# A change to a kernel

A Trainium2 kernel in Tile for eight cores. Each change is traced through the code before it is run; then its result is given, and at the end why.

## The inputs

From the reference program:

~~~python
D_MODEL = 1024
BATCH = 1
SEQ = 256
DEPTH = 1
GRID_W = 64
CTX_LEN = 256
W_CONV = 1024
CONV_K = 31
W_LRU = 1024
LRU_HEADS = 8
LRU_HEAD_DIM = W_LRU // LRU_HEADS
LRU_CONV_K = 4
LRU_C = 8.0
N_GROUPS = 4
EXPERTS_PER_GROUP = 4
N_EXPERTS = N_GROUPS * EXPERTS_PER_GROUP
TOP_K_IN_GROUP = 2
D_EXPERT = 512
EPS = 1e-6
SPLITS = (W_CONV, 2 * W_CONV, 2 * W_CONV + W_LRU, 2 * W_CONV + 2 * W_LRU, 2 * W_CONV + 2 * W_LRU + D_MODEL)
REC0 = 2 * W_CONV + W_LRU
REC1 = 2 * W_CONV + 2 * W_LRU
IN_COLS = 2 * W_CONV + 2 * W_LRU + 2 * D_MODEL
kernel_name = "hybrid_conformer_rglru_hmoe_prefix_block"
~~~

The reference program's inputs, by name, type and shape, before any split over the cores:

~~~text
x: bfloat16 [1, 256, 1024]
c: bfloat16 [1, 1024]
ctx: bfloat16 [1, 256, 1024]
c_ctx: bfloat16 [1024]
w_ada: bfloat16 [1, 1024, 6144]
b_ada: bfloat16 [1, 6144]
g_mix: bfloat16 [1, 1024]
w_in: bfloat16 [1, 1024, 6144]
b_in: bfloat16 [1, 6144]
conv_w: bfloat16 [1, 31, 1024]
conv_b: bfloat16 [1, 1024]
ln_g: bfloat16 [1, 1024]
ln_b: bfloat16 [1, 1024]
w_pa: bfloat16 [1, 1024, 1024]
lru_conv_w: bfloat16 [1, 4, 1024]
lru_conv_b: bfloat16 [1, 1024]
w_r_f: bfloat16 [1, 8, 128, 128]
b_r_f: bfloat16 [1, 8, 128]
w_i_f: bfloat16 [1, 8, 128, 128]
b_i_f: bfloat16 [1, 8, 128]
lam_f: bfloat16 [1, 1024]
w_r_b: bfloat16 [1, 8, 128, 128]
b_r_b: bfloat16 [1, 8, 128]
w_i_b: bfloat16 [1, 8, 128, 128]
b_i_b: bfloat16 [1, 8, 128]
lam_b: bfloat16 [1, 1024]
w_pb: bfloat16 [1, 1024, 1024]
w_o: bfloat16 [1, 1024, 1024]
g_ffn: bfloat16 [1, 1024]
w_grp: bfloat16 [1, 1024, 4]
b_grp: bfloat16 [1, 4]
w_er: bfloat16 [1, 1024, 16]
b_er: bfloat16 [1, 16]
w_gate: bfloat16 [1, 16, 1024, 512]
w_up: bfloat16 [1, 16, 1024, 512]
w_down: bfloat16 [1, 16, 512, 1024]
g_final: bfloat16 [1024]
~~~

## The kernel

This version passes the check below.

~~~python
from concourse import mybir
import concourse.bass as bass
DT = mybir.dt
F32, F16, BF16 = DT.float32, DT.float16, DT.bfloat16
ACT = mybir.ActivationFunctionType
OP = mybir.AluOpType
AX = mybir.AxisListType
ALL = ("core_a", "core_b", "hbm")
G8 = [list(range(8))]
C = 96
EPS = 1e-6
TAPS = 31
def input_shard_spec():
    own = {
        "conv_w": (None, None, ALL),
        "conv_b": (None, ALL),
        "ln_g": (None, ALL),
        "ln_b": (None, ALL),
        "w_pa": (None, None, ALL),
        "lru_conv_w": (None, None, ALL),
        "lru_conv_b": (None, ALL),
        "lam_f": (None, ALL),
        "lam_b": (None, ALL),
        "w_pb": (None, None, ALL),
        "w_o": (None, None, ALL),
        "w_grp": (None, ALL, None),
        "w_er": (None, ALL, None),
        "w_gate": (None, ALL, None, None),
        "w_up": (None, ALL, None, None),
        "w_down": (None, ALL, None, None),
    }
    for s in ("r", "i"):
        for d in ("f", "b"):
            own[f"w_{s}_{d}"] = (None, ALL, None, None)
            own[f"b_{s}_{d}"] = (None, ALL, None)
    return own
def kernel(tc, ins, outs):
    with tc.sbuf_pool(name="sb", bufs=1) as sb, tc.psum_pool(name="ps", bufs=8) as pp:
        with tc.manual_schedule():
            build(tc, ins, outs[0], sb, pp)
def build(tc, ins, out, sb, pp):
    nc = tc.nc
    V, S, T, PL = nc.vector, nc.scalar, nc.tensor, nc.gpsimd
    def t(shape, dt, name, tag=None):
        return sb.tile(shape, dt, name=name, tag=tag or name)
    def bank(name, shape=(128, 512), dt=F32):
        return pp.tile(list(shape), dt, name=name, tag="bank")
    def load(dst, src, after=None, q=nc.sync):
        d = q.dma_start(out=dst, in_=src)
        if after is not None:
            tc.add_manual_dep(d.ins, after.ins.name, mybir.DependencyInfo(mybir.DependencyClass.Sync, mybir.DependencyReason.DATA), reason="keeps the queues free for the exchange")
        return d
    cc_sb = t([128, 2, 8], BF16, "cc_sb")
    pr1 = t([56, 128], BF16, "pr1")
    prA = t([42, 128], BF16, "prA")
    lamc = t([128, 2], BF16, "lamc")
    prC = t([4, 128], BF16, "prC")
    xin = t([128, 4, 1024], BF16, "xin")
    dact = t([128, 4], F32, "dact")
    eps_t = t([128, 1], F32, "eps_t")
    wm = t([128, 512], F16, "wm")
    V.memset(eps_t[:], EPS)
    V.memset(wm[:], 0.0)
    for i, n in enumerate(("lam_f", "lam_b")):
        load(lamc[:, i:i + 1], ins[n][0].rearrange("(p o) -> p o", o=1), q=PL)
    load(cc_sb[:, 0, :], ins["c"][0].rearrange("(p k) -> p k", k=8))
    load(cc_sb[:, 1, :], ins["c_ctx"][:].rearrange("(p k) -> p k", k=8), q=S)
    S.activation(dact[:, 0:1], eps_t[:], ACT.Tanh)
    def load_x(b, q=nc.sync, after=None):
        load(xin[:, b, :], (ins["ctx"] if b < 2 else ins["x"])[0, (b % 2) * 128:(b % 2) * 128 + 128, :], after, q)
    load_x(0, S)
    pid = nc.partition_id()
    wada = ins["w_ada"][0].rearrange("(p k) c -> p k c", k=8)
    wa1 = t([128, 8, 256], BF16, "wa1")
    load(pr1[0:48, :], ins["b_ada"][0].rearrange("(r c) -> r c", c=128), q=S)
    load(prA[35:36, :], ins["lru_conv_b"][:], q=S)
    load(prA[36:42, :], ins["b_in"][0].rearrange("(j c) -> j c", j=6)[:, bass.ds(pid * 128, 128)], q=S)
    load_x(2)
    load_x(3)
    load(wa1[:], wada[:, :, bass.ds(pid * 256, 256)])
    win = ins["w_in"][0].rearrange("(k p) c -> p k c", p=128)
    w_in = [t([128, 8, 128], BF16, f"win{j}") for j in range(6)]
    wa2 = t([128, 8, 512], BF16, "wa2")
    pr3 = t([19, 128], BF16, "pr3")
    xo = t([128, 2, 128], BF16, "xo")
    wr16 = t([128, 20], BF16, "wr16")
    br = t([1, 20], BF16, "br")
    wg_lru = t([128, 4, 128], BF16, "wg_lru")
    wp = {n: t([128, 8, 128], BF16, n) for n in ("w_pb", "w_pa", "w_o")}
    wgt = [t([128, 8, 512], BF16, f"w_gate{e}") for e in range(2)]
    wup = [t([128, 8, 512], BF16, f"w_up{e}") for e in range(2)]
    wdn = [t([128, 4, 1024], BF16, f"wdn{e}") for e in range(2)]
    def load_win(j, after=None):
        load(w_in[j][:], win[:, :, bass.ds(pid * 128 + j * 1024, 128)], after)
    def load_expert(n, e, after=None, ks=(0, 8)):
        w = {"w_gate": wgt, "w_up": wup, "w_down": wdn}[n][e]
        nk = w.shape[1]
        k0, k1 = ks[0], min(ks[1], nk)
        load(w[:, k0:k1, :], ins[n][0, e].rearrange("(k p) f -> p k f", p=128)[:, k0:k1, :], after)
    a1r = t([128, 8, 4], F32, "a1r")
    a2r = t([128, 8, 4], F32, "a2r")
    lbr = t([128, 8, 20], F32, "lbr")
    st2r = t([128, 8, 4], F32, "st2r")
    y_h = [t([128, 8, 128], F16, f"y_all{b}") for b in range(2)]
    s_h = [t([128, 8, 128], F16, f"s_all{b}") for b in range(2)]
    m_h = [t([128, 8, 128], F16, f"m_all{b}") for b in range(2)]
    st5r = t([128, 8, 42], F32, "st5r")
    xs_all = t([128, 8, 256], F16, "xs_all")
    xres = t([128, 8, 32], F16, "xres")
    r6 = [t([128, 8, 128], F16, f"r6{h}") for h in range(2)]
    r6b = t([128, 8, 256], F16, "r6b")
    jr = t([128, 8, 4], F32, "jr")
    o_q = [t([128, 8, 256], BF16, f"o{q}") for q in range(4)]
    dsts = [a1r, a2r, lbr, st2r, *y_h, *s_h, *m_h, st5r, xs_all, xres, *r6, r6b, jr, *o_q]
    with tc.collective(replica_groups=G8, shared_outs=[d[:] for d in dsts], sems=len(dsts)) as cc:
        sem = {id(d): s for d, s in zip(dsts, cc.sems)}
        def gather(dst, src, a2a=False, rows=(0, 128), by_channel=False):
            kw = dict(rearrange="R p S f -> S p R f") if a2a else dict(repeat="R p f -> S p R f")
            if by_channel:
                kw = dict(repeat="R (a k) f -> S (R a) k f", sizes={"k": 8})
            d = dst[rows[0]:rows[1]]
            inc = cc.remote_dma_broadcast_einops(d, src, remote_sem=sem[id(dst)], **kw)
            cc.wait_inc(sem[id(dst)], inc, acquire=[d])
        ones32 = t([128, 128], F32, "ones32")
        V.memset(ones32[:], 1.0)
        id32 = t([128, 128], F32, "id32")
        PL.memset(id32[:], 0.0)
        PL.affine_select(out=id32[:], in_=id32[:], compare_op=OP.not_equal, fill=1.0, base=0, pattern=[[-1, 128]], channel_multiplier=1)
        load(pr1[48:56, :], ins["g_mix"][0].rearrange("(r c) -> r c", c=128), q=PL)
        load(prA[0:31, :], ins["conv_w"][0], q=PL)
        load(prA[31:35, :], ins["lru_conv_w"][0], q=PL)
        for i, n in enumerate(("b_r_f", "b_i_f", "b_r_b", "b_i_b")):
            load(prC[i:i + 1, :], ins[n][0], q=PL)
        cf = t([128, 2, 8], F32, "cf")
        V.tensor_scalar(cf[:], cc_sb[:], scalar1=0.5, scalar2=None, op0=OP.mult)
        id16 = t([128, 128], F16, "id16")
        V.tensor_copy(id16[:], id32[:])
        idb = t([128, 128], BF16, "idb")
        V.tensor_copy(idb[:], id32[:])
        ones16 = t([128, 128], F16, "ones16")
        V.memset(ones16[:], 1.0)
        inv16 = t([128, 1], F16, "inv16")
        V.memset(inv16[:], 1.0 / 1024)
        mhalf = t([128, 4], F32, "mhalf")
        V.memset(mhalf[:], -0.5)
        quarter = t([128, 1], F32, "quarter")
        V.memset(quarter[:], 0.25)
        xrp = t([128, 2, 259], F16, "xrp")
        V.memset(xrp[:, :, 0:2], 0.0)
        V.memset(xrp[:, :, 258:259], 0.0)
        zp = t([128, 4, 94], F16, "zp")
        V.memset(zp[:, :, 0:15], 0.0)
        V.memset(zp[:, :, 79:94], 0.0)
        wbank = bank("wbank")
        def warm(n):
            for _ in range(n):
                T.matmul(wbank[:], wm[:, 0:128], wm[:], start=True, stop=True)
        cth = t([128, 2, 8], F32, "cth")
        S.activation(cth[:], cf[:], ACT.Tanh)
        sc16 = t([128, 8, 2], F16, "sc16")
        V.scalar_tensor_tensor(sc16[:].rearrange("p k v -> p v k"), cth[:], 1.0, cf[:], op0=OP.add, op1=OP.mult)
        ss = t([128, 6], F32, "ss")
        rs = t([128, 4], F32, "rs")
        vs = t([128, 4], F32, "vs")
        dr = t([128, 4, 128], F16, "dr")
        junk = t([128, 2, 1024], F16, "junk")
        def sq_act(b, lo, hi, col):
            S.activation(junk[:, 0, lo:hi], xin[:, b, lo:hi], ACT.Square, accum_out=ss[:, col:col + 1])
        def sq_dve(b, lo, hi, col):
            return V.scalar_tensor_tensor(junk[:, 1, lo:hi], xin[:, b, lo:hi], 1.0, xin[:, b, lo:hi], op0=OP.mult, op1=OP.mult, accum_out=ss[:, col:col + 1])
        lab = t([128, 2], F32, "lab")
        S.activation(lab[:], lamc[:], ACT.Abs)
        lex = t([128, 2], F32, "lex")
        ex = S.activation(lex[:], lab[:], ACT.Exp, scale=-1.0)
        lln = t([128, 2], F32, "lln")
        S.activation(lln[:], lex[:], ACT.Ln, bias=ones32[:, 0:1])
        sq_act(3, 0, 512, 2)
        S.activation(dact[:, 2:3], lln[:, 0:1], ACT.Tanh)
        warm(13)
        load_x(1, after=ex)
        load_win(3, sq_dve(0, 0, 1024, 0))
        lmx = t([128, 2], F32, "lmx")
        V.tensor_scalar(lmx[:], lamc[:], scalar1=-1.0, scalar2=0.0, op0=OP.mult, op1=OP.max)
        sq_dve(2, 0, 1024, 1)
        sp = t([128, 2], F32, "sp")
        V.tensor_add(sp[:], lmx[:], lln[:])
        sq_dve(3, 512, 1024, 4)
        pa1 = bank("pa1")
        for b in range(2):
            for k in range(8):
                e1 = T.matmul(pa1[:, 2 * b:2 * b + 2], wa1[:, k, b * 128:b * 128 + 128], sc16[:, k, :], start=(k == 0), stop=(k == 7))
        a1s = t([128, 4], F32, "a1s")
        V.tensor_copy(a1s[:], pa1[:, 0:4])
        gather(a1r, a1s[:])
        for j in (1, 0):
            load_win(j, e1)
        for i, n in enumerate(("w_r_f", "w_i_f", "w_r_b", "w_i_b")):
            load(wg_lru[:, i, :], ins[n][0, 0])
        load_win(2)
        load(pr3[0:8, :], ins["g_ffn"][0].rearrange("(r c) -> r c", c=128))
        load(pr3[8:16, :], ins["g_final"][:].rearrange("(r c) -> r c", c=128))
        load(pr3[16:17, :], ins["conv_b"][:])
        load(pr3[17:18, :], ins["ln_g"][:])
        load(pr3[18:19, :], ins["ln_b"][:])
        load_win(4)
        load_win(5)
        for n in ("w_pb", "w_pa", "w_o"):
            load(wp[n][:], ins[n][0].rearrange("(p k) c -> p k c", k=8))
        load(xo[:], ins["x"][0].rearrange("(b p) d -> p b d", p=128)[:, :, bass.ds(pid * 128, 128)])
        wr_v, br_v = (w[:].rearrange("p (g c) -> p g c", c=5) for w in (wr16, br))
        load(wr_v[:, :, 0:1], ins["w_grp"][0].rearrange("p (g c) -> p g c", c=1))
        load(wr_v[:, :, 1:5], ins["w_er"][0].rearrange("p (g c) -> p g c", c=4))
        load(br_v[:, :, 0:1], ins["b_grp"][:].rearrange("p (g c) -> p g c", c=1))
        load(br_v[:, :, 1:5], ins["b_er"][:].rearrange("p (g c) -> p g c", c=4))
        load(wa2[:], wada[:, :, bass.ds(pid * 512 + 2048, 512)])
        load_expert("w_gate", 0, ks=(0, 5))
        ptp = bank("ptp", (128, 1024), BF16)
        T.transpose(ptp[:, 128:184], pr1[:], idb[0:56, 0:56])
        ptpA = bank("ptpA", (128, 1024), BF16)
        T.transpose(ptpA[:, 0:42], prA[:], idb[0:42, 0:42])
        warm(7)
        sq_act(1, 0, 512, 3)
        def rstd(c):
            V.tensor_scalar(vs[:, c], ss[:, c], scalar1=1.0 / 1024, scalar2=EPS, op0=OP.mult, op1=OP.add)
            PL.tensor_tensor(out=rs[:, c], in0=vs[:, c], in1=mhalf[:, c], op=OP.pow)
        def diag(b, c, eng=V):
            eng.tensor_scalar(dr[:, b, :], id16[:], scalar1=rs[:, c:c + 1], scalar2=None, op0=OP.mult)
        m4 = t([128, 2], F32, "m4")
        V.tensor_scalar(m4[:], sp[:], scalar1=-4.0, scalar2=None, op0=OP.mult)
        V.tensor_add(ss[:, 2:3], ss[:, 2:3], ss[:, 4:5])
        rstd(slice(1, 3))
        pt1 = t([128, 56], F32, "pt1")
        V.tensor_copy(pt1[:], ptp[:, 128:184])
        sq_dve(1, 512, 1024, 5)
        diag(2, 1)
        diag(3, 2)
        a1 = t([128, 16, 2], F32, "a1")
        V.tensor_add(a1[:], a1r[:].rearrange("p r (b v) -> p (r b) v", v=2), pt1[:, 0:16].unsqueeze(2).broadcast_to([128, 16, 2]))
        V.tensor_add(ss[:, 3:4], ss[:, 3:4], ss[:, 5:6])
        g1 = t([128, 8, 2], F32, "g1")
        V.scalar_tensor_tensor(g1[:], a1[:, 8:16, :], 1.0, pt1[:, 48:56].unsqueeze(2).broadcast_to([128, 8, 2]), op0=OP.add, op1=OP.mult)
        rstd(slice(0, 4, 3))
        ptA = t([128, 42], F32, "ptA")
        V.tensor_copy(ptA[:], ptpA[:, 0:42])
        sh16 = t([128, 8, 2], F16, "sh16")
        V.tensor_copy(sh16[:], a1[:, 0:8, :])
        ptAh = t([128, 2], F32, "ptAh")
        PL.tensor_scalar(ptAh[:], ptA[:, 40:42], scalar1=0.5, scalar2=None, op0=OP.mult)
        pb = bank("pb", (128, 6, 2))
        bj = t([128, 6, 2], F32, "bj")
        def shift(j):
            for k in range(8):
                T.matmul(pb[:, j, :], w_in[j][:, k, :], sh16[:, k, :], start=(k == 0), stop=(k == 7))
            V.tensor_scalar(bj[:, j, :], pb[:, j, :], scalar1=ptA[:, 36 + j:37 + j], scalar2=1.0 if j in (2, 3) else 0.5, op0=OP.add, op1=OP.mult)
        hx = t([128, 8, 512], F16, "hx")
        for q in (1, 0):
            v = 1 - q
            lo = 256 * q
            for kk in range(4):
                tp = bank(f"tp{q}{kk}", (128, 2, 256))
                for k2 in range(2):
                    k = kk * 2 + k2
                    for b in range(2):
                        T.matmul(tp[:, k2, b * 128:b * 128 + 128], xin[:, 2 * q + b, k * 128:k * 128 + 128], dr[:, 2 * q + b, :], start=True, stop=True)
                if kk % 2 == 0:
                    for k in (kk * 2, kk * 2 + 1):
                        S.activation(hx[:, k, lo:lo + 256], tp[:, k % 2, :], ACT.Identity, scale=g1[:, k, v:v + 1])
                else:
                    V.tensor_tensor(hx[:, 2 * kk:2 * kk + 2, lo:lo + 256], tp[:], g1[:, 2 * kk:2 * kk + 2, v:v + 1].broadcast_to([128, 2, 256]), op=OP.mult)
                if (q, kk) == (1, 1):
                    diag(0, 0)
                    diag(1, 3)
            if q == 1:
                shift(3)
        def pcol(i):
            return ptA[:, i:i + 1]
        dg = t([128, 35, 128], BF16, "dg")
        for lo_, hi_ in ((31, 35), (0, 8), (8, 16), (16, 24), (24, TAPS)):
            PL.tensor_tensor(out=dg[:, lo_:hi_, :], in0=idb[:].unsqueeze(1).broadcast_to([128, hi_ - lo_, 128]), in1=ptA[:, lo_:hi_].unsqueeze(2).broadcast_to([128, hi_ - lo_, 128]), op=OP.mult)
        def proj(j, lo, n, ps):
            for k in range(8):
                T.matmul(ps, w_in[j][:, k, :], hx[:, k, lo:lo + n], start=(k == 0), stop=(k == 7))
        pxr = [bank("pxr0"), bank("pxr1")]
        xc = t([128, 512], F16, "xc")
        pv = bank("pv")
        thv = t([128, 256], F32, "thv")
        pu = bank("pu")
        py = bank("py")
        proj(3, 256, 256, pxr[1][:, 0:256])
        S.activation(xrp[:, 1, 2:258], pxr[1][:, 0:256], ACT.Identity, bias=bj[:, 3, 0:1])
        proj(3, 0, 256, pxr[0][:, 0:256])
        V.tensor_scalar(xrp[:, 0, 2:258], pxr[0][:, 0:256], scalar1=bj[:, 3, 1:2], scalar2=None, op0=OP.add)
        def conv4(h):
            p = bank(f"pxc{h}")
            for i in range(4):
                T.matmul(p[:, 0:256], dg[:, 31 + i, :], xrp[:, h, i:i + 256], start=(i == 0), stop=(i == 3))
            return p
        pc1 = conv4(1)
        S.activation(xc[:, 256:512], pc1[:, 0:256], ACT.Identity, bias=pcol(35))
        shift(1)
        pc0 = conv4(0)
        V.tensor_scalar(xc[:, 0:256], pc0[:, 0:256], scalar1=pcol(35), scalar2=None, op0=OP.add)
        proj(1, 256, 256, pv[:, 0:256])
        S.activation(thv[:], pv[:, 0:256], ACT.Tanh, bias=bj[:, 1, 0:1], scale=0.5)
        pts = bank("pts", (128, 1024), BF16)
        T.transpose(pts[:, 128:132], prC[:], idb[0:4, 0:4])
        ptCh = t([128, 4], F32, "ptCh")
        V.tensor_scalar(ptCh[:], pts[:, 128:132], scalar1=0.5, scalar2=None, op0=OP.mult)
        th, a_, bx, e2, sq = {}, {}, {}, {}, {}
        def gate(i):
            pg = bank(f"pg{i}")
            T.matmul(pg[:], wg_lru[:, i, :], xc[:], start=True, stop=True)
            th[i] = t([128, 512], F32, f"th{i}")
            S.activation(th[i][:], pg[:], ACT.Tanh, bias=ptCh[:, i:i + 1], scale=0.5)
        def a_of(d):
            a_[d] = t([128, 512], F32, f"a{d}")
            S.activation(a_[d][:], th[2 * d][:], ACT.Exp, bias=m4[:, d:d + 1], scale=m4[:, d:d + 1])
        def e2_of(d):
            e2[d] = t([128, 512], F32, f"e2{d}")
            PL.tensor_mul(e2[d][:], a_[d][:], a_[d][:])
        def bx_of(d, eng):
            bx[d] = t([128, 512], F16, f"bx{d}")
            eng.scalar_tensor_tensor(bx[d][:], th[2 * d + 1][:], 1.0, xc[:], op0=OP.add, op1=OP.mult)
        gate(0)
        gate(2)
        proj(0, 256, 256, pu[:, 0:256])
        shift(0)
        uh = t([128, 256], F32, "uh")
        V.tensor_scalar(uh[:], pu[:, 0:256], scalar1=0.5, scalar2=bj[:, 0, 0:1], op0=OP.mult, op1=OP.add)
        V.scalar_tensor_tensor(zp[:, :, 15:79], thv[:].rearrange("p (r n) -> p r n", r=4), 1.0, uh[:].rearrange("p (r n) -> p r n", r=4), op0=OP.add, op1=OP.mult)
        proj(2, 256, 256, py[:, 0:256])
        shift(2)
        a_of(0)
        e2_of(0)
        a_of(1)
        e2_of(1)
        gate(1)
        gate(3)
        yg = t([128, 256], F32, "yg")
        y2 = t([128, 256], F32, "y2")
        y3 = t([128, 256], F32, "y3")
        V.tensor_scalar(yg[:], py[:, 0:256], scalar1=bj[:, 2, 0:1], scalar2=None, op0=OP.add)
        V.tensor_mul(y2[:], yg[:], yg[:])
        V.scalar_tensor_tensor(y3[:], y2[:], 1.0 / 0.044715, yg[:], op0=OP.add, op1=OP.mult)
        thy = t([128, 256], F32, "thy")
        S.activation(thy[:], y3[:], ACT.Tanh, scale=0.7978845608028654 * 0.044715)
        pp3 = bank("pp3", (128, 1024), BF16)
        T.transpose(pp3[:, 0:19], pr3[:], idb[0:19, 0:19])
        pt3 = t([128, 19], F32, "pt3")
        V.tensor_copy(pt3[:], pp3[:, 0:19])
        pt3h = t([128, 3], F32, "pt3h")
        V.tensor_scalar(pt3h[:], pt3[:, 16:19], scalar1=0.5, scalar2=None, op0=OP.mult)
        bx_of(0, V)
        bx_of(1, V)
        gy = t([128, 256], F32, "gy")
        PL.tensor_scalar(gy[:], thy[:], scalar1=1.0, scalar2=None, op0=OP.add)
        PL.tensor_mul(gy[:], gy[:], yg[:])
        pz = bank("pz")
        for i in range(TAPS):
            T.matmul(pz[:, 0:256].rearrange("p (r n) -> p r n", r=4), dg[:, i, :], zp[:, :, i:i + 64], start=(i == 0), stop=(i == TAPS - 1))
        for d in range(2):
            sq[d] = t([128, 512], F16, f"sq{d}")
            S.activation(sq[d][:], e2[d][:], ACT.Sqrt, bias=quarter[:], scale=-0.25)
        zc = t([128, 256], F16, "zc")
        zq = t([128, 256], BF16, "zq")
        S.activation(zc[:], pz[:, 0:256], ACT.Identity, bias=pt3[:, 16:17])
        V.tensor_mul(bx[0][:], bx[0][:], sq[0][:])
        PL.tensor_mul(bx[1][:], bx[1][:], sq[1][:])
        e2q = S.activation(zq[:], zc[:], ACT.Square)
        pst = bank("pst")
        for b in range(2):
            T.matmul(pst[:, b:b + 1], zc[:, b * 128:b * 128 + 128], inv16[:], start=True, stop=True)
        for b in range(2):
            T.matmul(pst[:, 2 + b:3 + b], zq[:, b * 128:b * 128 + 128], inv16[:], start=True, stop=True)
        h0, h1 = th[0], th[2]
        st2 = t([128, 4], F32, "st2")
        S.activation(st2[:], pst[:, 0:4], ACT.Identity)
        S.activation(dact[:, 3:4], st2[:, 0:1], ACT.Tanh)
        gather(st2r, st2[:])
        load_expert("w_gate", 0, e2q, ks=(5, 8))
        load_expert("w_up", 0, e2q, ks=(0, 3))
        pzT = bank("pzT", (128, 1024), F16)
        for b in range(2):
            T.transpose(pzT[:, b * 128:b * 128 + 128], zc[:, b * 128:b * 128 + 128], id16[:])
        zS = t([128, 256], F16, "zS")
        S.activation(zS[:], pzT[:, 0:256], ACT.Identity)
        pgab = bank("pgab")
        proj(4, 256, 256, pgab[:, 0:256])
        proj(5, 256, 256, pgab[:, 256:512])
        pbm = bank("pbm", (128, 2, 2))
        for j in (4, 5):
            for k in range(8):
                T.matmul(pbm[:, j - 4, :], w_in[j][:, k, :], sh16[:, k, :], start=(k == 0), stop=(k == 7))
        V.tensor_tensor_scan(h0[:], a_[0][:], bx[0][:], 0.0, op0=OP.mult, op1=OP.add)
        hs = t([128, 256], F32, "hs", tag="thy")
        yb = t([128, 2, 128], F16, "yb")
        mom = t([128, 4], F32, "mom")
        msq = t([128, 2], F32, "msq")
        var = t([128, 2], F32, "var")
        def scan1(b, prev):
            c = slice(256 + b * 128, 384 + b * 128)
            V.tensor_tensor_scan(h1[:, c][:, ::-1], a_[1][:, c][:, ::-1], bx[1][:, c][:, ::-1], prev, op0=OP.mult, op1=OP.add)
        def hs_of(b):
            c = slice(256 + b * 128, 384 + b * 128)
            V.tensor_add(hs[:, b * 128:b * 128 + 128], h0[:, c], h1[:, c])
        def yb_of(b):
            d = V.scalar_tensor_tensor(yb[:, b, :], hs[:, b * 128:b * 128 + 128], 0.5, gy[:, b * 128:b * 128 + 128], op0=OP.mult, op1=OP.mult)
            gather(y_h[b], yb[:, b, :], by_channel=True)
            return d
        V.tensor_tensor_scan(h1[:, 0:256][:, ::-1], a_[1][:, 0:256][:, ::-1], bx[1][:, 0:256][:, ::-1], 0.0, op0=OP.mult, op1=OP.add)
        scan1(1, h1[:, 0:1])
        hs_of(1)
        ey = yb_of(1)
        load_expert("w_up", 0, ey, ks=(3, 4))
        scan1(0, h1[:, 384:385])
        V.tensor_reduce(mom[:], st2r[:].rearrange("p r c -> p c r"), axis=AX.X, op=OP.add)
        hs_of(0)
        V.tensor_mul(msq[:], mom[:, 0:2], mom[:, 0:2])
        V.tensor_sub(var[:], mom[:, 2:4], msq[:])
        lr = t([128, 2], F32, "lr")
        V.tensor_scalar(var[:], var[:], scalar1=0.0, scalar2=EPS, op0=OP.max, op1=OP.add)
        yb_of(0)
        PL.tensor_tensor(out=lr[:], in0=var[:], in1=mhalf[:, 0:2], op=OP.pow)
        zn = t([128, 2, 128], F16, "zn")
        zt = t([128, 256], F32, "zt")
        zh = t([128, 256], F32, "zh", tag="uh")
        s16 = t([128, 2, 128], F16, "s16")
        pzn = {}
        def zn_of(b, eng):
            eng.tensor_scalar(zn[:, b, :], zS[:, b * 128:b * 128 + 128], scalar1=mom[:, b:b + 1], scalar2=lr[:, b:b + 1], op0=OP.subtract, op1=OP.mult)
        zn_of(1, V)
        zn_of(0, V)
        V.scalar_tensor_tensor(bj[:, 4:6, :], pbm[:], 0.5, ptAh[:].unsqueeze(2).broadcast_to([128, 2, 2]), op0=OP.mult, op1=OP.add)
        for b in (1, 0):
            for i in range(2):
                pzn[b, i] = bank(f"pzn{b}{i}", (128, 1024), F16)
                T.transpose(pzn[b, i][:, 0:128], zn[:, b, :], id16[:])
            c = slice(b * 128, b * 128 + 128)
            S.activation(zt[:, c], pzn[b, 0][:, 0:128], ACT.Tanh, bias=pt3h[:, 2:3], scale=pt3h[:, 1:2])
        S.activation(zh[:, 0:128], pzn[0, 1][:, 0:128], ACT.Identity, bias=pt3h[:, 2:3], scale=pt3h[:, 1:2])
        pa2 = bank("pa2")
        for b in range(4):
            for k in range(8):
                T.matmul(pa2[:, 2 * b:2 * b + 2], wa2[:, k, b * 128:b * 128 + 128], sc16[:, k, :], start=(k == 0), stop=(k == 7))
        pxo = bank("pxo", (128, 1024), BF16)
        for b in range(2):
            T.transpose(pxo[:, b * 128:b * 128 + 128], xo[:, b, :], idb[:])
        a2s = t([128, 4], F32, "a2s")
        S.activation(a2s[:], pa2[:, 0:8].rearrange("p (b v) -> p b v", v=2)[:, :, 0], ACT.Identity)
        tha = t([128, 256], F32, "tha")
        thb = t([128, 256], F32, "thb")
        S.activation(thb[:], pgab[:, 256:512], ACT.Tanh, bias=bj[:, 5, 0:1], scale=0.5)
        S.activation(tha[:], pgab[:, 0:256], ACT.Tanh, bias=bj[:, 4, 0:1], scale=0.5)
        S.activation(dact[:, 0:1], zt[:, 0:1], ACT.Sqrt, bias=eps_t[:], scale=0.0)
        def zh_of(b):
            V.tensor_scalar(zh[:, b * 128:b * 128 + 128], pzn[b, 1][:, 0:128], scalar1=pt3h[:, 1:2], scalar2=pt3h[:, 2:3], op0=OP.mult, op1=OP.add)
        def s16_of(b):
            d = V.scalar_tensor_tensor(s16[:, b, :], zt[:, b * 128:b * 128 + 128], 1.0, zh[:, b * 128:b * 128 + 128], op0=OP.add, op1=OP.mult)
            gather(s_h[b], s16[:, b, :], by_channel=True)
            return d
        zh_of(1)
        s16_of(1)
        e3 = s16_of(0)
        gather(a2r, a2s[:])
        load_expert("w_up", 0, e3, ks=(4, 7))
        xt = t([128, 256], F32, "xt", tag="yg")
        V.tensor_copy(xt[:], pxo[:, 0:256])
        wr32 = t([128, 20], F32, "wr32")
        V.tensor_copy(wr32[:], wr16[:])
        br32 = t([1, 20], F32, "br32")
        V.tensor_scalar(br32[:], br[:], scalar1=0.125, scalar2=None, op0=OP.mult)
        a2 = t([128, 32], F32, "a2")
        def a2_of():
            V.tensor_add(a2[:], a2r[:].rearrange("p r b -> p (r b)"), pt1[:, 16:48])
            V.tensor_copy(ow[:, 2:3], a2[:, bass.ds(pid + 8, 1)])
        ow = t([128, 3], F32, "ow")
        shb = t([128, 128], F32, "shb")
        g2 = t([128, 8], F32, "g2")
        pm = [bank(f"pm{b}") for b in range(2)]
        plb = bank("plb")
        mb = t([128, 256], F32, "mb", tag="y3")
        ma = t([128, 256], F32, "ma", tag="y2")
        m16 = t([128, 2, 128], F16, "m16")
        pmb = [bank(f"pmb{b}") for b in range(2)]
        def branch(ps, w, z):
            for k in range(8):
                T.matmul(ps[:, 0:128], wp[w][:, k, :], z[:, k, :], start=(k == 0), stop=(k == 7))
        warm(3)
        branch(pmb[1], "w_pb", y_h[1])
        warm(1)
        branch(pmb[0], "w_pb", y_h[0])
        branch(pm[1], "w_pa", s_h[1])
        branch(pm[0], "w_pa", s_h[0])
        lbs = t([128, 20], F32, "lbs")
        for b in (1, 0):
            c = slice(b * 128, b * 128 + 128)
            V.scalar_tensor_tensor(mb[:, c], thb[:, c], 1.0, pmb[b][:, 0:128], op0=OP.add, op1=OP.mult)
        a2_of()
        for b in (1, 0):
            c = slice(b * 128, b * 128 + 128)
            V.scalar_tensor_tensor(ma[:, c], tha[:, c], 1.0, pm[b][:, 0:128], op0=OP.add, op1=OP.mult)
            e4 = V.tensor_add(m16[:, b, :], ma[:, c], mb[:, c])
            gather(m_h[b], m16[:, b, :], by_channel=True)
            if b == 1:
                V.tensor_scalar(shb[:], ones32[:], scalar1=ow[:, 2:3], scalar2=None, op0=OP.mult)
        T.matmul(plb[:, 0:20], shb[:], wr32[:], start=True, stop=False)
        T.matmul(plb[:, 0:20], ones32[0:1, :], br32[:], start=False, stop=True)
        V.scalar_tensor_tensor(g2[:], a2[:, 16:24], 1.0, pt3[:, 0:8], op0=OP.add, op1=OP.mult)
        V.tensor_scalar(ow[:, 0:1], a2[:, bass.ds(pid, 1)], scalar1=0.5, scalar2=None, op0=OP.mult)
        V.tensor_copy(ow[:, 1:2], g2[:, bass.ds(pid, 1)])
        V.tensor_copy(lbs[:], plb[:, 0:20])
        gather(lbr, lbs[:])
        load_expert("w_up", 0, e4, ks=(7, 8))
        load_expert("w_gate", 1, e4, ks=(0, 5))
        wrg = t([128, 20], F32, "wrg")
        V.tensor_scalar(wrg[:], wr16[:], scalar1=ow[:, 1:2], scalar2=None, op0=OP.mult)
        gfd = t([128, 8, 128], BF16, "gfd", tag="win4")
        for k in range(8):
            V.tensor_scalar(gfd[:, k, :], idb[:], scalar1=pt3[:, 8 + k:9 + k], scalar2=None, op0=OP.mult)
        tri = t([128, 128], F16, "tri")
        PL.affine_select(out=tri[:], in_=ones16[:], compare_op=OP.is_gt, fill=0.0, base=0, pattern=[[1, 128]], channel_multiplier=-1)
        iot = t([128, 3 * C], F16, "iot")
        PL.iota(iot[:], pattern=[[1, 3 * C]], base=1, channel_multiplier=0, allow_small_or_imprecise_dtypes=True)
        warm(3)
        po = [bank(f"po{b}") for b in range(2)]
        prt = bank("prt")
        pxs = bank("pxs", (128, 256), F16)
        x2 = t([128, 256], F32, "x2", tag="gy")
        xs16 = t([128, 256], F16, "xs16")
        xq = t([128, 256], BF16, "xq")
        for b in (1, 0):
            for k in range(8):
                T.matmul(po[b][:, 0:128], wp["w_o"][:, k, :], m_h[b][:, k, :], start=(k == 0), stop=(k == 7))
        cs = [slice(b * 128, b * 128 + 128) for b in range(2)]
        def x2_of(b):
            V.scalar_tensor_tensor(x2[:, cs[b]], po[b][:, 0:128], ow[:, 0:1], xt[:, cs[b]], op0=OP.mult, op1=OP.add)
            S.activation(xq[:, cs[b]], x2[:, cs[b]], ACT.Square)
        def hi(b):
            V.tensor_scalar(xs16[:, cs[b]], x2[:, cs[b]], scalar1=ow[:, 1:2], scalar2=None, op0=OP.mult)
        x2_of(1)
        hi(1)
        x2_of(0)
        hi(0)
        for b in (1, 0):
            c = cs[b]
            T.matmul(prt[:, 21 * b:21 * b + 20], x2[:, c], wrg[:], start=True, stop=True)
            T.matmul(prt[:, 21 * b + 20:21 * b + 21], xq[:, c], ones16[:, 0:1], start=True, stop=True)
            if b == 1:
                T.transpose(pxs[:, c], xs16[:, c], id16[:])
        T.transpose(pxs[:, cs[0]], xs16[:, cs[0]], id16[:])
        xsn = t([128, 256], F16, "xsn")
        x2h = t([128, 256], F16, "x2h")
        PL.tensor_copy(x2h[:], x2[:])
        st5 = t([128, 42], F32, "st5")
        e5 = V.tensor_copy(st5[:], prt[:, 0:42])
        gather(st5r, st5[:])
        S.activation(xsn[:], pxs[:], ACT.Identity)
        gather(xs_all, xsn[:])
        gather(xres, x2h[:].rearrange("p (s n) -> p s n", s=8), a2a=True)
        load_expert("w_gate", 1, e5, ks=(5, 8))
        load_expert("w_up", 1)
        load_expert("w_down", 0)
        for h_ in range(2):
            load(wdn[1][:, :, h_ * 512:h_ * 512 + 512], ins["w_down"][0, 1].rearrange("(k p) f -> p k f", p=128)[:, :, h_ * 512:h_ * 512 + 512])
        lb = t([128, 20], F32, "lb")
        V.tensor_reduce(lb[:], lbr[:].rearrange("p r c -> p c r"), axis=AX.X, op=OP.add)
        lb9 = t([128, 1, 9], F32, "lb9")
        V.tensor_copy(lb9[:, 0, 0:5], lb[:, bass.ds(pid // 2 * 5, 5)])
        V.tensor_copy(lb9[:, 0, 5:9], lb[:, 0:20:5])
        lgr = st5r[:].rearrange("p r (b c) -> p b c r", b=2)
        ssq = t([128, 2], F32, "ssq")
        V.tensor_reduce(ssq[:], lgr[:, :, 20, :], axis=AX.X, op=OP.add)
        rms = t([128, 2], F32, "rms")
        S.activation(rms[:], ssq[:], ACT.Sqrt, bias=eps_t[:], scale=1.0 / 1024)
        S.activation(dact[:, 1:2], rms[:, 0:1], ACT.Exp)
        own9 = t([128, 2, 9], F32, "own9")
        V.tensor_reduce(own9[:, :, 5:9], lgr[:, :, 0:20:5, :], axis=AX.X, op=OP.add)
        V.tensor_reduce(own9[:, :, 0:5], lgr[:, :, bass.ds(pid // 2 * 5, 5), :], axis=AX.X, op=OP.add)
        lo = t([128, 2, 9], F32, "lo")
        V.tensor_tensor(lo[:], lb9[:].broadcast_to([128, 2, 9]), rms[:].unsqueeze(2).broadcast_to([128, 2, 9]), op=OP.mult)
        V.tensor_add(lo[:], lo[:], own9[:])
        lg4 = lo[:, :, 5:9]
        gm = t([128, 2], F32, "gm")
        V.tensor_reduce(gm[:], lg4, axis=AX.X, op=OP.max)
        ahead = t([128, 2, 4, 4], F32, "ahead")
        V.tensor_tensor(ahead[:], lo[:, :, 1:5].unsqueeze(2).broadcast_to([128, 2, 4, 4]), lo[:, :, 1:5].unsqueeze(3).broadcast_to([128, 2, 4, 4]), op=OP.is_gt)
        isg = t([128, 2, 1], F32, "isg")
        V.tensor_tensor(isg[:], lo[:, :, 0:1], gm[:].unsqueeze(2), op=OP.is_ge)
        cnt_ = t([128, 2, 4], F32, "cnt_")
        V.tensor_reduce(cnt_[:], ahead[:], axis=AX.X, op=OP.add)
        mo = t([128, 2, 4], F16, "mo")
        V.scalar_tensor_tensor(mo[:], cnt_[:], 1.5, isg[:].broadcast_to([128, 2, 4]), op0=OP.is_lt, op1=OP.mult)
        r2 = t([128, 2], F32, "r2")
        V.reciprocal(r2[:], rms[:])
        own2 = bass.ds(pid % 2 * 2, 2)
        mown = t([128, 2, 2], F32, "mown")
        V.tensor_copy(mown[:], mo[:, :, own2])
        gd = t([128, 2, 4], F32, "gd")
        V.tensor_sub(gd[:], lg4, gm[:].unsqueeze(2).broadcast_to([128, 2, 4]))
        ge = t([128, 2, 4], F32, "ge")
        V.tensor_mul(ge[:], gd[:], r2[:].unsqueeze(2).broadcast_to([128, 2, 4]))
        S.activation(ge[:], ge[:], ACT.Exp)
        S.activation(dact[:, 0:1], ge[:, 0, 0:1], ACT.Silu)
        warm(13)
        ppos = bank("ppos")
        T.matmul(ppos[:, 0:2], tri[:], mo[:, 0, own2], start=True, stop=True)
        T.matmul(ppos[:, 2:4], tri[:], mo[:, 1, own2], start=True, stop=False)
        T.matmul(ppos[:, 2:4], ones16[:], mo[:, 0, own2], start=False, stop=True)
        warm(5)
        posf = t([128, 2, 2], F32, "posf")
        V.scalar_tensor_tensor(posf[:], ppos[:, 0:4].rearrange("p (b e) -> p b e", b=2), 1.0, mown[:], op0=OP.add, op1=OP.mult)
        def slot_mat(p, name, scale):
            pm_ = t([128, 2, 2, C], F16, f"{name}{p}", tag=name)
            for b in range(2):
                for e in range(2):
                    (PL if p == 0 and (b, e) == (1, 1) else V).tensor_scalar(pm_[:, b, e, :], iot[:, p * C:p * C + C], scalar1=posf[:, b, e:e + 1], scalar2=scale(b, e), op0=OP.is_equal, op1=OP.mult)
            return pm_
        def gather_mat(p):
            return slot_mat(p, "P", lambda b, e: r2[:, b:b + 1])
        P0 = gather_mat(0)
        def most_of():
            lga = t([128, 2, 20], F32, "lga")
            for b in range(2):
                V.tensor_reduce(lga[:, b, :], lgr[:, b, 0:20, :], axis=AX.X, op=OP.add)
            for b in range(2):
                V.scalar_tensor_tensor(lga[:, b, :], lb[:], rms[:, b:b + 1], lga[:, b, :], op0=OP.mult, op1=OP.add)
            pen = t([128, 2, 4], F32, "pen")
            V.tensor_scalar(pen[:], gd[:], scalar1=0.0, scalar2=-3e38, op0=OP.is_lt, op1=OP.mult)
            em = t([128, 2, 16], F32, "em")
            V.tensor_add(em[:].rearrange("p b (g e) -> p b g e", g=4), lga[:].rearrange("p b (g c) -> p b g c", c=5)[:, :, :, 1:5], pen[:].unsqueeze(3).broadcast_to([128, 2, 4, 4]))
            top = t([128, 2, 8], F32, "top")
            for b in range(2):
                V.max(top[:, b, :], em[:, b, :])
            mask = t([128, 2, 16], F16, "mask")
            V.tensor_tensor(mask[:], em[:], top[:, :, 1:2].broadcast_to([128, 2, 16]), op=OP.is_ge)
            return mask
        def weights():
            gs = t([128, 2], F32, "gs")
            V.tensor_reduce(gs[:], ge[:], axis=AX.X, op=OP.add)
            two = t([128, 2, 4], F32, "two")
            V.scalar_tensor_tensor(two[:], cnt_[:], 1.5, lo[:, :, 1:5], op0=OP.is_lt, op1=OP.mult)
            hg = t([128, 2], F32, "hg")
            V.reciprocal(hg[:], gs[:])
            tsum = t([128, 2], F32, "tsum")
            V.tensor_reduce(tsum[:], two[:], axis=AX.X, op=OP.add)
            V.tensor_scalar(hg[:], hg[:], scalar1=0.5, scalar2=None, op0=OP.mult)
            lead = t([128, 2, 4], F32, "lead")
            V.scalar_tensor_tensor(lead[:], lo[:, :, 1:5], 2.0, tsum[:].unsqueeze(2).broadcast_to([128, 2, 4]), op0=OP.mult, op1=OP.subtract)
            V.tensor_mul(lead[:], lead[:], r2[:].unsqueeze(2).broadcast_to([128, 2, 4]))
            tl = t([128, 2, 4], F32, "tl")
            S.activation(tl[:], lead[:], ACT.Tanh, scale=0.5)
            cb = t([128, 2, 2], F32, "cb")
            V.scalar_tensor_tensor(cb[:], tl[:, :, own2], 1.0, hg[:].unsqueeze(2).broadcast_to([128, 2, 2]), op0=OP.add, op1=OP.mult)
            return cb
        st = {}
        def moe_front(p, pm_):
            hm = t([128, 8, 2 * C], F16, f"hm{p}", tag="hx")
            for k in range(8):
                ph = bank(f"ph{p}_{k}")
                for b in range(2):
                    T.matmul(ph[:, 0:2 * C], xs_all[:, k, b * 128:b * 128 + 128], pm_[:, b].rearrange("p e c -> p (e c)"), start=(b == 0), stop=(b == 1))
                if k % 2 == 0:
                    V.tensor_scalar(hm[:, k, :], ph[:, 0:2 * C], scalar1=a2[:, 8 + k:9 + k], scalar2=None, op0=OP.add)
                else:
                    S.activation(hm[:, k, :], ph[:, 0:2 * C], ACT.Identity, bias=a2[:, 8 + k:9 + k])
            return hm
        def scatter_mat(p):
            return slot_mat(p, "Pc", lambda b, e: st["cb"][:, b, e:e + 1])
        def moe_back(p, hm, mats, write, late=None):
            pgu, ac = {}, []
            for e in range(2):
                for w, nm in ((wgt, "g"), (wup, "u")):
                    ps = bank(f"p{nm}{p}{e}", (128, 4, 128))
                    pgu[nm, e] = ps
                    for f in range(4):
                        if "pc" not in pgu and (e, nm, f) == (0, "g", 1):
                            pgu["pc"] = mats()
                        for k in range(8):
                            T.matmul(ps[:, f, 0:C], w[e][:, k, f * 128:f * 128 + 128], hm[:, k, e * C:e * C + C], start=(k == 0), stop=(k == 7))
                sg = t([128, 4, C], F32, f"sg{p}{e}", tag=("win0", "win2")[e])
                S.activation(sg[:], pgu["g", e][:, :, 0:C], ACT.Silu)
                if e == 1 and late is not None:
                    late()
                a = t([128, 4, C], F16, f"ac{p}{e}", tag=f"ac{e}")
                V.tensor_mul(a[:], sg[:], pgu["u", e][:, :, 0:C])
                ac.append(a)
            y16 = []
            for e in range(2):
                yy = t([C, 1024], F16, f"yy{p}{e}", tag=("win3", "win1")[e])
                for h_ in range(2):
                    pd = bank(f"pd{p}{e}{h_}")
                    for f in range(4):
                        T.matmul(pd[0:C, :], ac[e][:, f, :], wdn[e][:, f, h_ * 512:h_ * 512 + 512], start=(f == 0), stop=(f == 3))
                    if h_ == 0:
                        V.tensor_copy(yy[:, 0:512], pd[0:C, :])
                    else:
                        S.activation(yy[:, 512:1024], pd[0:C, :], ACT.Identity)
                y16.append(yy)
                if e == 0:
                    pS = bank(f"pS{p}", (128, 2, 256), F16)
                    for e_ in range(2):
                        for b in range(2):
                            T.transpose(pS[0:C, e_, b * 128:b * 128 + 128], pgu["pc"][:, b, e_, :], id16[:])
                    Sm = t([C, 2, 256], F16, f"Sm{p}", tag="Sm")
                    V.tensor_copy(Sm[:], pS[0:C])
            for k in range(8):
                pq = bank(f"pq{p}_{k}")
                for e in range(2):
                    T.matmul(pq[:, 0:256], y16[e][:, k * 128:k * 128 + 128], Sm[:, e, :], start=(e == 0), stop=(e == 1))
                write(k, pq[:, 0:256])
        hm0 = moe_front(0, P0)
        acc = t([128, 2, 8, 4, 32], F16, "acc", tag="junk")
        def write0(k, ps):
            o = acc[:, k // 4, :, k % 4, :]
            if k % 2 == 0:
                V.tensor_scalar(o, ps.rearrange("p (s n) -> p s n", s=8), scalar1=a2[:, 24 + k:25 + k], scalar2=None, op0=OP.mult)
            else:
                S.activation(o, ps.rearrange("p (s n) -> p s n", s=8), ACT.Identity, scale=a2[:, 24 + k:25 + k])
            if k % 4 == 3:
                gather(r6[k // 4], acc[:, k // 4].rearrange("p s k n -> p s (k n)"), a2a=True)
        cnti = t([1, 1], mybir.dt.int32, "cnti")
        def mats0():
            st["cb"] = weights()
            pc0 = scatter_mat(0)
            mask = most_of()
            st["mask"] = mask
            return pc0
        def late0():
            mask = st["mask"]
            pcn = bank("pcn")
            T.matmul(pcn[0:1, 0:16], ones16[:, 0:1], mask[:, 0, :], start=True, stop=False)
            T.matmul(pcn[0:1, 0:16], ones16[:, 0:1], mask[:, 1, :], start=False, stop=True)
            cnt = t([1, 1], F32, "cnt")
            V.tensor_reduce(cnt[:], pcn[0:1, 0:16], axis=AX.X, op=OP.max)
            V.tensor_copy(cnti[:], cnt[:])
        moe_back(0, hm0, mats0, write0, late0)
        of = t([128, 256], BF16, "of")
        def final(arm):
            xrf = xres[:].rearrange("p k n -> p (k n)")
            pf = [bank(f"pf{arm}{h}") for h in range(2)]
            pss = bank(f"pss{arm}")
            pyo = [bank(f"pyo{arm}{i}") for i in range(2)]
            xf16 = t([128, 8, 32], F16, f"xf16{arm}", tag="xf16")
            xfq = t([128, 8, 32], BF16, f"xfq{arm}", tag="xfq")
            late = [[r6b[:, r, h * 128:h * 128 + 128] for r in range(8)] if arm else [] for h in range(2)]
            for h in range(2):
                T.matmul(pf[h][:, 0:128], id16[:], xrf[:, h * 128:h * 128 + 128], start=True, stop=False)
            for h in range(2):
                parts = late[h] + [r6[h][:, r, :] for r in range(8)]
                for n, z in enumerate(parts):
                    T.matmul(pf[h][:, 0:128], id16[:], z, start=False, stop=(n == len(parts) - 1))
                ks = slice(4 * h, 4 * h + 4)
                S.activation(xfq[:, ks, :].rearrange("p k n -> p (k n)"), pf[h][:, 0:128], ACT.Square)
                V.tensor_copy(xf16[:, ks, :].rearrange("p k n -> p (k n)"), pf[h][:, 0:128])
            for h in range(2):
                for q in range(4):
                    for k in range(4 * h, 4 * h + 4):
                        T.matmul(pss[32 * q:32 * q + 32, 0:1], xfq[:, k, :], ones16[:, 0:1], start=(k == 0), stop=(k == 7))
                for k in range(4 * h, 4 * h + 4):
                    q = k // 2
                    T.matmul(pyo[k % 2][32 * q:32 * q + 32, 0:128], xf16[:, k, :], gfd[:, k, :], start=True, stop=True)
            rfl = t([128, 1], F32, f"rfl{arm}", tag="rfl")
            S.activation(rfl[:], pss[:, 0:1], ACT.Sqrt, bias=eps_t[:], scale=1.0 / 1024)
            rf = t([128, 1], F32, f"rf{arm}", tag="rf")
            V.reciprocal(rf[:], rfl[:])
            V.tensor_scalar(of[:, 0:128], pyo[0][:, 0:128], scalar1=rf[:], scalar2=None, op0=OP.mult)
            S.activation(of[:, 128:256], pyo[1][:, 0:128], ACT.Identity, scale=rf[:])
        S.activation(dact[:, 2:3], eps_t[:], ACT.Sqrt)
        most = nc.values_load(cnti[0:1, 0:1], min_val=0, max_val=256)
        with tc.If(most > C, preferred_fallthrough_block=False) as overflow:
            accx = t([128, 8, 256], F32, "accx", tag="xin")
            accb = t([128, 8, 8, 32], F16, "accb", tag="wa1")
            def write1(k, ps):
                V.tensor_scalar(accx[:, k, :], ps, scalar1=a2[:, 24 + k:25 + k], scalar2=None, op0=OP.mult)
            def write2(k, ps):
                V.scalar_tensor_tensor(accb[:, :, k, :], ps.rearrange("p (s n) -> p s n", s=8), a2[:, 24 + k:25 + k], accx[:, k, :].rearrange("p (s n) -> p s n", s=8), op0=OP.mult, op1=OP.add)
            for p, wr in ((1, write1), (2, write2)):
                moe_back(p, moe_front(p, gather_mat(p)), lambda: scatter_mat(p), wr)
            gather(r6b, accb[:].rearrange("p s k n -> p s (k n)"), a2a=True)
            final(1)
        with overflow.Else():
            final(0)
        gather(jr, a1s[:])
        for q in range(4):
            gather(o_q[q], of[32 * q:32 * q + 32, :], rows=(32 * q, 32 * q + 32))
    od = out[0].rearrange("(r t) (q c) -> q t r c", t=32, q=4)
    for q in range(4):
        eng = nc.sync if q % 2 == 0 else nc.scalar
        eng.dma_start(out=od[q], in_=o_q[q][32 * q:32 * q + 32])
~~~

## The check

Each version is built for the chip and then run in the instruction-level simulator with its race detector on. The run must end, and the outputs must be finite and agree with the reference within bounds. A version can fail by a data race, a semaphore race, a deadlock, NaN or inf, wrong values, a read of memory that it has not written, or a refusal by the build. The simulator fills memory that was never written with NaN and refuses most reads of bytes that still belong to an earlier tile. Tile gives a tile its slot at its first write; tiles of one tag take their slots in the order in which the code first writes them, while other ready work may be reordered; a deadlock over slots is found when the kernel is built.

## Change 1, to the kernel above

~~~diff
--- before.py
+++ after.py
@@ -378,7 +378,6 @@
         S.activation(dact[:, 3:4], st2[:, 0:1], ACT.Tanh)
         gather(st2r, st2[:])
         load_expert("w_gate", 0, e2q, ks=(5, 8))
-        load_expert("w_up", 0, e2q, ks=(0, 3))
         pzT = bank("pzT", (128, 1024), F16)
         for b in range(2):
             T.transpose(pzT[:, b * 128:b * 128 + 128], zc[:, b * 128:b * 128 + 128], id16[:])
@@ -391,6 +390,13 @@
         for j in (4, 5):
             for k in range(8):
                 T.matmul(pbm[:, j - 4, :], w_in[j][:, k, :], sh16[:, k, :], start=(k == 0), stop=(k == 7))
+        pa2 = bank("pa2")
+        for b in range(4):
+            for k in range(8):
+                T.matmul(pa2[:, 2 * b:2 * b + 2], wa2[:, k, b * 128:b * 128 + 128], sc16[:, k, :], start=(k == 0), stop=(k == 7))
+        pxo = bank("pxo", (128, 1024), BF16)
+        for b in range(2):
+            T.transpose(pxo[:, b * 128:b * 128 + 128], xo[:, b, :], idb[:])
         V.tensor_tensor_scan(h0[:], a_[0][:], bx[0][:], 0.0, op0=OP.mult, op1=OP.add)
         hs = t([128, 256], F32, "hs", tag="thy")
         yb = t([128, 2, 128], F16, "yb")
@@ -410,17 +416,16 @@
         V.tensor_tensor_scan(h1[:, 0:256][:, ::-1], a_[1][:, 0:256][:, ::-1], bx[1][:, 0:256][:, ::-1], 0.0, op0=OP.mult, op1=OP.add)
         scan1(1, h1[:, 0:1])
         hs_of(1)
+        V.tensor_reduce(mom[:], st2r[:].rearrange("p r c -> p c r"), axis=AX.X, op=OP.add)
         ey = yb_of(1)
-        load_expert("w_up", 0, ey, ks=(3, 4))
-        scan1(0, h1[:, 384:385])
-        V.tensor_reduce(mom[:], st2r[:].rearrange("p r c -> p c r"), axis=AX.X, op=OP.add)
-        hs_of(0)
         V.tensor_mul(msq[:], mom[:, 0:2], mom[:, 0:2])
         V.tensor_sub(var[:], mom[:, 2:4], msq[:])
         lr = t([128, 2], F32, "lr")
         V.tensor_scalar(var[:], var[:], scalar1=0.0, scalar2=EPS, op0=OP.max, op1=OP.add)
+        scan1(0, h1[:, 384:385])
+        PL.tensor_tensor(out=lr[:], in0=var[:], in1=mhalf[:, 0:2], op=OP.pow)
+        hs_of(0)
         yb_of(0)
-        PL.tensor_tensor(out=lr[:], in0=var[:], in1=mhalf[:, 0:2], op=OP.pow)
         zn = t([128, 2, 128], F16, "zn")
         zt = t([128, 256], F32, "zt")
         zh = t([128, 256], F32, "zh", tag="uh")
@@ -438,13 +443,6 @@
             c = slice(b * 128, b * 128 + 128)
             S.activation(zt[:, c], pzn[b, 0][:, 0:128], ACT.Tanh, bias=pt3h[:, 2:3], scale=pt3h[:, 1:2])
         S.activation(zh[:, 0:128], pzn[0, 1][:, 0:128], ACT.Identity, bias=pt3h[:, 2:3], scale=pt3h[:, 1:2])
-        pa2 = bank("pa2")
-        for b in range(4):
-            for k in range(8):
-                T.matmul(pa2[:, 2 * b:2 * b + 2], wa2[:, k, b * 128:b * 128 + 128], sc16[:, k, :], start=(k == 0), stop=(k == 7))
-        pxo = bank("pxo", (128, 1024), BF16)
-        for b in range(2):
-            T.transpose(pxo[:, b * 128:b * 128 + 128], xo[:, b, :], idb[:])
         a2s = t([128, 4], F32, "a2s")
         S.activation(a2s[:], pa2[:, 0:8].rearrange("p (b v) -> p b v", v=2)[:, :, 0], ACT.Identity)
         tha = t([128, 256], F32, "tha")
@@ -462,7 +460,7 @@
         s16_of(1)
         e3 = s16_of(0)
         gather(a2r, a2s[:])
-        load_expert("w_up", 0, e3, ks=(4, 7))
+        load_expert("w_up", 0, e3, ks=(0, 3))
         xt = t([128, 256], F32, "xt", tag="yg")
         V.tensor_copy(xt[:], pxo[:, 0:256])
         wr32 = t([128, 20], F32, "wr32")
@@ -485,10 +483,11 @@
         def branch(ps, w, z):
             for k in range(8):
                 T.matmul(ps[:, 0:128], wp[w][:, k, :], z[:, k, :], start=(k == 0), stop=(k == 7))
-        warm(3)
+        warm(1)
         branch(pmb[1], "w_pb", y_h[1])
         warm(1)
         branch(pmb[0], "w_pb", y_h[0])
+        warm(2)
         branch(pm[1], "w_pa", s_h[1])
         branch(pm[0], "w_pa", s_h[0])
         lbs = t([128, 20], F32, "lbs")
@@ -510,8 +509,8 @@
         V.tensor_copy(ow[:, 1:2], g2[:, bass.ds(pid, 1)])
         V.tensor_copy(lbs[:], plb[:, 0:20])
         gather(lbr, lbs[:])
-        load_expert("w_up", 0, e4, ks=(7, 8))
-        load_expert("w_gate", 1, e4, ks=(0, 5))
+        load_expert("w_up", 0, e4, ks=(4, 8))
+        load_expert("w_gate", 1, e4, ks=(0, 2))
         wrg = t([128, 20], F32, "wrg")
         V.tensor_scalar(wrg[:], wr16[:], scalar1=ow[:, 1:2], scalar2=None, op0=OP.mult)
         gfd = t([128, 8, 128], BF16, "gfd", tag="win4")
@@ -557,7 +556,7 @@
         S.activation(xsn[:], pxs[:], ACT.Identity)
         gather(xs_all, xsn[:])
         gather(xres, x2h[:].rearrange("p (s n) -> p s n", s=8), a2a=True)
-        load_expert("w_gate", 1, e5, ks=(5, 8))
+        load_expert("w_gate", 1, e5, ks=(2, 8))
         load_expert("w_up", 1)
         load_expert("w_down", 0)
         for h_ in range(2):
~~~

### Trace

1. The diff, hunk by hunk.
- Hunk 1 removes `load_expert("w_up", 0, e2q, ks=(0, 3))`, which touches `wup[0]` rows k 0..2.
- Hunk 2 moves the `pa2` block (32 matmuls) and the `pxo` block (two transposes) to before the first scan. It touches tag "bank", `wa2`, `sc16` and `xo`.
- Hunk 3 removes `load_expert("w_up", 0, ey, ks=(3, 4))`. It moves the `mom` reduce ahead of `yb_of(1)`, moves `msq` and `var` ahead of `scan1(0)`, and moves the Pool `pow` ahead of `hs_of(0)` and `yb_of(0)`.
- Hunk 4 removes `pa2` and `pxo` at the old place.
- Hunk 5 changes the load after `e3` from ks (4, 7) to (0, 3).
- Hunk 6 changes `warm(3)` to `warm(1)` and adds `warm(2)` between the branch groups.
- Hunk 7 changes `w_up` 0 after `e4` from (7, 8) to (4, 8), and `w_gate` 1 from (0, 5) to (0, 2).
- Hunk 8 changes `w_gate` 1 after `e5` from (5, 8) to (2, 8).

2. Banks: can the moved `pa2` and `pxo` starve the pool of 8? `wbank` stays live to the last `warm`. At the two new first writes, the earlier tiles `pz`, `pst` and `pzT` have their readers (`zc`, `st2`, `zS`) issued earlier on ScalarE. `pp3` and `pts` have theirs earlier on VectorE. At the first write of `pzn[0, 1]` the set is `wbank`, `pgab`, `pbm`, `pa2`, `pxo`, `pzn10`, `pzn11`, `pzn00` and `pzn01`, which is nine. One must go before that write. `pbm` is read by `V.scalar_tensor_tensor(bj[:, 4:6, :], pbm[:], ...)`, which stands before the transposes and needs only `pbm` and `ptAh`. That leaves eight. `pzn10` is also freed by the first `zt` activation, which waits only for its own transpose. The pool therefore does not run dry.

3. Can the later banks deadlock? `pmb[1]`, `pmb[0]`, `pm[1]`, `pm[0]` and `plb` follow. The freeing readers are `a2s` for `pa2`, `thb` and `tha` for `pgab`, the `zt` activations, `zh_of(1)` and the ScalarE `zh` for `pzn`, and `xt` for `pxo`. All come before the branch matmuls in the code, and none reads a branch result. No cycle appears.

4. Does the moved `pa2` wait on something behind it? It reads `wa2` and `sc16`. The `wa2` load is issued on the sync queue before `load_expert("w_gate", 0, ks=(0, 5))`, so ahead of the loads tied to `e2q`, `e3` and `e4`. `sc16` is written near the top, and `xo` is loaded before `wa2`. TensorE may stall for those bytes, but none of those loads waits for anything the stalled matmuls produce.

5. The reordered statistics. `mom` now waits for `st2r` before `yb_of(1)`. Each core sends `st2` through `gather(st2r, st2[:])` earlier, from a ScalarE result of `pst`, and no core's `st2` depends on `yb`. So there is no cross-core cycle. `msq` reads `mom`, `var` reads both, the `pow` on Pool reads the finished `var` and `mhalf`, and `zn_of` reads `lr` afterwards. The operands of the `pow` are SBUF tiles, which suits Pool.

6. `scan1(0, h1[:, 384:385])` still follows `scan1(1, ...)`, which writes h1 columns 384..511, so its seed is written. `hs_of(0)` still follows `scan1(0)`, and `yb_of(0)` still follows `hs_of(0)`. The values of the two gathers `y_h[1]` and `y_h[0]` are unchanged, and each has its own semaphore from `sem[id(dst)]`.

7. `w_gate` expert 1: pieces (0, 2) and (2, 8) join to cover rows 0..7. `w_gate` expert 0: (0, 5) and (5, 8) cover 0..7. Does `w_up` expert 0 still cover 0..7? Before the change its pieces were (0, 3), (3, 4), (4, 7) and (7, 8), a complete cover. After it, the remaining calls are `load_expert("w_up", 0, e3, ks=(0, 3))` and `load_expert("w_up", 0, e4, ks=(4, 8))`.

8. Running `load_expert` on them: `nk` is 8. The first call has k0 = 0, k1 = 3 and writes `wup[0][:, 0:3, :]`. The second has k0 = 4, k1 = min(8, 8) = 8 and writes `wup[0][:, 4:8, :]`. Row k = 3 is in neither slice. Its writer was the removed `ks=(3, 4)` call in hunk 3, and none of the other calls names it.

9. Could another line fill row 3? `load_expert("w_up", 1)` has e = 1, so it writes `wup[1]`. The tiles named `w_up0` and `w_up1` have their own tags, since `t` uses `tag or name`, and no other tile is given tag `w_up0`. No memset touches `wup`. So 512 bf16 elements, 1024 bytes, on each of 128 partitions are never written.

10. Is row 3 read? In `moe_back(0, ...)`, e = 0 and nm = "u" use `w = wup`. The inner loop is `for k in range(8)` with `w[e][:, k, f * 128:f * 128 + 128]`. At f = 0, k = 0..2 read written rows. At k = 3 the stationary operand is `wup[0][:, 3, 0:128]`, which nothing wrote. The last trip, f = 3, k = 7, reads a written row, but f = 1, 2 and 3 each meet k = 3 again. The block runs on every core and lies outside the `If`, so the read is unconditional.

11. What would follow if the read went through: the fill is NaN, so `pgu["u", 0]` turns NaN, `V.tensor_mul(a[:], sg[:], ...)` carries it into `ac0`, and both `pd` and `pq` take it to the output. The NaN is downstream of the unwritten read.

12. The warm-ups: `warm(1)`, `warm(1)`, `warm(2)` all write `wbank` from `wm`, which is zeroed at the top. They are TensorE-only writes of a bank that no other engine reads.

13. Weighing: the reorderings in hunks 2 and 3 and the split of `w_gate` 1 close. The riskiest of them, nine banks around `pzn01`, closes with the `bj` read of `pbm`. The gap in `w_up` expert 0 is certain on every schedule: row 3 lost its only writer and is read in the first `moe_back`. The forecast is a failure by a read of never-written SBUF. NaN in the outputs is the same fault seen later, and would be its name only if the simulator lets the read itself pass.

Verdict before the run: it reads memory that it has not written, or goes out of bounds (chance of passing: 2 in 100).

### Result

The version read memory that it had not written, or went out of bounds.

~~~text
concourse.bass_interp.WorkerFailure: Worker process crashed during simulation: 2 (exit code 1), 3 (exit code 1), 4 (exit code 1), 5 (exit code 1), 6 (exit code 1), 7 (exit code 1), 8 (exit code 1)
Worker 2 raised RuntimeError: Attempt to read data for sbuf tensor w_up0_150 (id: 33) accessed memory that's uninitialized
(The other workers' errors are in this exception's `raised`, and on stderr.)
~~~

## Trying a fix

Steps 7 to 10 found this fault: `w_up0_150` in the message is the tile `wup[0]`, whose row k = 3 has no writer once `ks=(3, 4)` is gone, between `ks=(0, 3)` after `e3` and `ks=(4, 8)` after `e4`. A repair must load row 3; starting the second piece at 3 does so without another load.

~~~diff
--- before.py
+++ after.py
@@ -510,5 +510,5 @@
         V.tensor_copy(lbs[:], plb[:, 0:20])
         gather(lbr, lbs[:])
-        load_expert("w_up", 0, e4, ks=(4, 8))
+        load_expert("w_up", 0, e4, ks=(3, 8))
         load_expert("w_gate", 1, e4, ks=(0, 2))
         wrg = t([128, 20], F32, "wrg")
~~~

Pieces (0, 3) and (3, 8) cover rows 0 to 7 of `wup[0]` with no overlap, and `w_gate` 1 is covered by (0, 2) and (2, 8). The load still waits for `e4`, and the first reader stands in `moe_back(0, ...)`. No tile and no DMA is added. What remains is a second fault hidden by the first, in the moved `pa2` and `pxo` banks or the reordered statistics; the trace closes both. Chance of passing: 93 in 100.

The patched version passed the check.

The run confirms that the unwritten read is gone and that the moved banks and statistics pass together; no hunk was tested alone, and the patched version was not run on a chip. The patch cures the fault with no new wait and keeps the change, giving up only that row 3 is now loaded after `e4`, no longer after `ey`. By the code, restoring the `ey` load of ks=(3, 4) would also do.

## Why change 1 failed

The check refuses this read of SBUF that was never written; that comes from its text and from the message. Before the change, the pieces (0, 3), (3, 4), (4, 7) and (7, 8) joined over every row that `moe_back` reads. A chip would be harmed too: by the code, expert 0's up projection would multiply whatever bytes that SBUF row held (not run).

The trace in hindsight. Steps 7 to 10 decided it, and they hold.

The message settles the tile, and the patched version, which adds only row 3 to the loads, settles the row.

To carry over. When a change re-cuts a buffer's load into pieces, list the remaining half-open ranges for that buffer and expert and check that they join without a gap over every row the consuming loop reads.
